# A change to a kernel

A Trainium2 kernel in raw Bass. Each change is traced through the code before it is run; then its result is given, and at the end why.

## The inputs

From the reference program:

~~~python
D_MODEL = 1024
BATCH = 1
SEQ = 512
DEPTH = 2
N_MIXERS = 4
DN_ALPHA = (2.0 * DEPTH) ** 0.25
DN_BETA = (8.0 * DEPTH) ** -0.25
LN_EPS = 1e-5
GDN_HEADS = 8
GDN_DK = D_MODEL // GDN_HEADS
GDN_DV = D_MODEL // GDN_HEADS
GDN_CONV = 4
GDN_CHUNK = 64
RET_HEADS = 4
RET_DK = D_MODEL // RET_HEADS
RET_DV = 2 * D_MODEL // RET_HEADS
RET_CHUNK = 128
RET_ROPE_BASE = 10000.0
GMLP_CHUNK = 128
GMLP_WIDTH = 2 * D_MODEL
GMLP_GROUPS = 8
SB_HEADS = 16
SB_DH = D_MODEL // SB_HEADS
SB_BLOCK = 128
FFN_HIDDEN = ((8 * D_MODEL // 3 + 255) // 256) * 256
FFN_CONV = 3
F32 = jnp.float32
DEPTH_2 = 1
HG_HEADS = 4
HG_HD = 128
HG_WIDTH = HG_HEADS * HG_HD
HG_CHUNK = 64
NSA_HEADS = 8
NSA_KV_HEADS = 2
NSA_HD = 64
NSA_GROUP = NSA_HEADS // NSA_KV_HEADS
NSA_WIDTH = NSA_HEADS * NSA_HD
NSA_KV_WIDTH = NSA_KV_HEADS * NSA_HD
N_BRANCH = 3
CMP_BLOCK = 32
CMP_STRIDE = 16
CMP_HIDDEN = 256
SLC_BLOCK = 64
SLC_TOPK = 16
SLC_Q_CHUNK = 64
WIN = 512
WIN_Q_BLOCK = 128
ROPE_DIM = NSA_HD // 4
def setup_inputs(seed=0):
    out = dict(first_inputs(seed))
    for name, value in second_inputs(seed + 1).items():
        if name != "x":
            out[name + "_2"] = value
    return out
def setup_inputs(seed=0):
    import zlib
    import numpy as np
    out = dict(_drawn_inputs(seed))
    spreads = {}
    factors = {'cond_b': 8.0,
     'ada_b': 4.429,
     'ffn_conv_b': 8.0,
     'gdn_norm_w': 8.0,
     'norm1_g_2': 6.833,
     'hg_norm_g_2': 22.073,
     'q_norm_g_2': 93.804,
     'k_norm_g_2': 30.593,
     'pe_cmp_2': 200.0,
     'norm2_g_2': 20.198,
     'conv_b_2': 20.775}
    for name, (base, spread) in spreads.items():
        noise = np.random.default_rng([zlib.crc32(name.encode()), seed]).standard_normal(out[name].shape)
        drawn = base * np.exp(spread * noise) if base else spread * noise
        out[name] = __import__('jax').numpy.asarray(drawn.astype(out[name].dtype))
    for name, factor in factors.items():
        out[name] = (out[name] * factor).astype(out[name].dtype)
    return out
~~~

## The kernel

This version passes the check below. Parts that the changes do not touch are left out, as marked.

~~~python
from contextlib import ExitStack
import numpy as np
import concourse.bass as bass
from concourse import mybir
ACT = mybir.ActivationFunctionType
ALU = mybir.AluOpType
F32 = mybir.dt.float32
I32 = mybir.dt.int32
AX = mybir.AxisListType.X
P = 128
D = 1024
T = 512
KC = D // P
NT = T // P
TH = T // 2
# ... lines 16 to 19 left out
FC = FF // P
GH = 8
RH, RDK, RDV = 4, 256, 512
# ... lines 23 to 28 left out
SLOTS = 3
SLOT = 4096
# ... lines 31 to 34 left out
    def tick(self, *name):
        self.n += 1
        if name:
            self.plan[(self.engine, *name)] = self.n
        return 1
    def mark(self, *name):
        self.plan[(self.engine, *name)] = self.n
# ... lines 42 to 72 left out
def program(nc, dr, out, plan):
    loads = load_order()
    load_at = {key: n for n, key in enumerate(loads)}
    with ExitStack() as ctx:
# ... lines 77 to 80 left out
        B = [ctx.enter_context(nc.psum_tensor(f"bank{i}", [P, 512], F32)) for i in range(8)]
        B4 = [b[:, :].rearrange("p (i c) -> p i c", c=P) for b in B]
        pe_done, act_done, dve_done, pool_done = (sem(n) for n in ("pe_done", "act_done", "dve_done", "pool_done"))
        ring_full = [sem(f"ring_full{s}") for s in range(SLOTS)]
# ... lines 85 to 92 left out
        PE, AC, DV, PO = (Steps(plan, e) for e in ("pe", "act", "dve", "pool"))
        DONE = {"pe": pe_done, "act": act_done, "dve": dve_done, "pool": pool_done}
        def at(*name):
            return plan.get(name, 1)
        ring = sb("ring", [P, SLOTS, SLOT])
        XT = sb("XT", [P, KC, T])
        HT = sb("HT", [P, KC, T])
        arena = sb("arena", [P, 26000])
# ... lines 101 to 107 left out
        mod1 = sb("mod1", [P, 3, 48])
# ... lines 109 to 115 left out
        wab = sb("wab", [P, KC, 64])
# ... lines 117 to 119 left out
        def region(offset, *shape):
            size = int(np.prod(shape))
            v = arena[:, offset:offset + size]
            if len(shape) == 2:
                v = v.rearrange("p (a b) -> p a b", b=shape[1])
            if len(shape) == 3:
                v = v.rearrange("p (a b c) -> p a b c", b=shape[1], c=shape[2])
            return v
# ... lines 128 to 131 left out
        def begin(eng, me, stage):
            n = stages.index(stage) if stage in stages else (stages.append(stage) or len(stages) - 1)
            if n and eng is not None:
                for other, steps in (("pe", PE), ("act", AC), ("dve", DV), ("pool", PO)):
                    v = plan.get((other, "end", stages[n - 1]), 0)
                    if v:
                        eng.wait_ge(DONE[other], v)
        def slot_of(pe, key):
            n = load_at[key]
            pe.wait_ge(ring_full[n % SLOTS], 16 * (n // SLOTS + 1))
            return ring[:, n % SLOTS, :]
# ... lines 143 to 146 left out
        def used(key):
            PE.mark("used", load_at[key])
# ... lines 149 to 206 left out
        squares = [region(19456 + n * T, T) for n in range(2)]
        rstd = region(18944, T)
        mean2 = region(18432, T)
        x_sum, sq_sum = mean2, rstd
        def pe_residual(pe, tag, key_of, kc, src, per_load, has_mean, has_squares=True):
            begin(pe, "pe", tag)
            for n in range(KC):
                w = units(pe, key_of(n // per_load), kc)
                bank = B[n % 2]
                if n >= 2:
                    pe.wait_ge(dve_done, at("dve", tag, "res", n - 2))
                for k in range(kc):
                    last = nc.tensor.matmul(bank[:, :], w[:, n % per_load, k, :], src(k), start=(k == 0), stop=(k == kc - 1))
                last.then_inc(pe_done, PE.tick(tag, "proj", n))
                if n % per_load == per_load - 1:
                    used(key_of(n // per_load))
            pe_sums(pe, tag, KC - 1, has_mean, has_squares)
        def pe_sums(pe, tag, last_chunk, has_mean, has_squares):
            if has_mean:
                pe.wait_ge(dve_done, at("dve", tag, "x_sum", KC - 2))
                nc.tensor.matmul(B[2][:, :], ones[:, 1, :], x_sum, start=True, stop=False)
            if has_squares:
                pe.wait_ge(dve_done, at("dve", tag, "sq_sum", KC - 2))
                nc.tensor.matmul(B[3][:, :], ones[:, 1, :], sq_sum, start=True, stop=False)
            if has_mean:
                pe.wait_ge(dve_done, at("dve", tag, "res", last_chunk))
                nc.tensor.matmul(B[2][:, :], ones[:, 1, :], XT[:, last_chunk, :], start=False, stop=True)
            if has_squares:
                pe.wait_ge(act_done, at("act", tag, "square", KC - 1))
                nc.tensor.matmul(B[3][:, :], ones[:, 1, :], squares[(KC - 1) % 2], start=False, stop=True)\
                    .then_inc(pe_done, PE.tick(tag, "sums", KC - 1))
            PE.mark("end", tag)
        def act_residual(act, tag):
            begin(act, "act", tag)
            for n in range(KC):
                act.wait_ge(dve_done, at("dve", tag, "res", n))
                if n >= 2:
                    act.wait_ge(dve_done, at("dve", tag, "sq_sum", max(n - 2, 1)))
                nc.scalar.activation(squares[n % 2], XT[:, n, :], ACT.Square).then_inc(act_done, AC.tick(tag, "square", n))
            AC.mark("end", tag)
# ... lines 247 to 255 left out
        def pe_up(pe, i):
# ... lines 257 to 268 left out
            def m1(j):
                A11, A12, A21, A22, Bg, Bx = operands(j)
# ... lines 271 to 273 left out
            def m2(j):
                A11, A12, A21, A22, Bg, Bx = operands(j)
                pe.wait_ge(act_done, at("act", tag, "m1", j))
                product(j, "M2", Bg[:, 0:TH], A12, HT[:, 4:8, 0:TH], False, 4 if j == 0 else None)
            def m7(j):
                A11, A12, A21, A22, Bg, Bx = operands(j)
# ... lines 280 to 285 left out
            def rest(j):
                A11, A12, A21, A22, Bg, Bx = operands(j)
                S1, S2, S4 = up_S[j % 2]
                pe.wait_ge(dve_done, at("dve", tag, "S1", j))
                product(j, "M5", Bg[:, TH:T], S1, up_T[0], True)
                pe.wait_ge(act_done, at("act", tag, "m7", j))
                if j == 0:
                    pe.wait_ge(dve_done, at("dve", tag, "T4"))
                product(j, "M4", Bx[:, 0:TH], A22, up_T[3], False)
                if j >= 2:
                    pe.wait_ge(dve_done, at("dve", tag, "U2", j - 2))
                pe.wait_ge(dve_done, at("dve", tag, "S4", j))
                product(j, "M6", Bx[:, TH:T], S2, up_T[1], True)
                pe.wait_ge(dve_done, at("dve", tag, "t", j))
                product(j, "M3", Bg[:, TH:T], S4, HT[:, 4:8, TH:T], False)
# ... lines 301 to 316 left out
        def pe_down(pe, i, has_mean, has_squares=True):
# ... lines 318 to 326 left out
            for p in range(KC // 2):
                wa, wb = (slot_of(pe, ("down", i, 2 * p + n))[:, 0:FC * P].rearrange("p (k n) -> p k n", n=P) for n in range(2))
                Bg, Bx = B[p % 2], B[4 + p % 2]
# ... lines 330 to 366 left out
        def act_down(act, i, has_squares=True):
            tag = f"down{i}"
            begin(None, None, tag)
            def square(m):
                act.wait_ge(dve_done, at("dve", tag, "res", ORDER[m]))
                if m >= 2:
                    act.wait_ge(dve_done, at("dve", tag, "sq_sum", max(m - 2, 1)))
                nc.scalar.activation(squares[m % 2], XT[:, ORDER[m], :], ACT.Square).then_inc(act_done, AC.tick(tag, "square", m))
# ... lines 375 to 390 left out
        def down_weights(dve, i, p):
            tag = f"down{i}"
            wa, wb = (ring[:, load_at[("down", i, 2 * p + n)] % SLOTS, 0:FC * P].rearrange("p (k n) -> p k n", n=P) for n in range(2))
            A11, A12, A21, A22 = wa[:, 0:KH2, :], wa[:, KH2:FC, :], wb[:, 0:KH2, :], wb[:, KH2:FC, :]
            def first():
# ... lines 396 to 398 left out
                nc.vector.tensor_tensor(dn_S1, A21, A22, ALU.add).then_inc(dve_done, DV.tick(tag, "S1", p))
                nc.vector.tensor_tensor(A21, A11, A21, ALU.subtract).then_inc(dve_done, DV.tick(tag, "S3", p))
# ... lines 401 to 404 left out
                nc.vector.tensor_tensor(dn_S2, dn_S1, A11, ALU.subtract).then_inc(dve_done, DV.tick(tag, "S2", p))
# ... lines 406 to 409 left out
                nc.vector.tensor_tensor(dn_S4, A12, dn_S2, ALU.subtract).then_inc(dve_done, DV.tick(tag, "S4", p))
# ... lines 411 to 413 left out
        def dve_down(dve, i, gate, mi, has_mean, has_squares=True):
            tag = f"down{i}"
            g = mod1 if mi < 2 else mod
            n_sum = [0]
            def add(n, half, src, gated, name=None):
                cols = (slice(0, TH), slice(TH, T), slice(0, T))[half]
                x = XT[:, n, cols]
                if half == 2:
                    x = x.rearrange("p (a t) -> p a t", a=2)
                ins = nc.vector.scalar_tensor_tensor(out=x, in0=src, scalar=g[:, mi, gate + n:gate + n + 1], in1=x, op0=ALU.mult, op1=ALU.add)
                ins.then_inc(dve_done, DV.tick(tag, *name) if name else DV.tick())
            def taken(n):
                m = n_sum[0]
                n_sum[0] += 1
                if has_mean and 0 < m < KC - 1:
                    dve.wait_ge(dve_done, DV.n)
                    nc.vector.tensor_tensor(x_sum, XT[:, ORDER[0], :] if m == 1 else x_sum, XT[:, n, :], ALU.add)\
                        .then_inc(dve_done, DV.tick(tag, "x_sum", m))
            for p in range(KC // 2):
                Bg, Bx, a, b = B[p % 2], B[4 + p % 2], 2 * p, 2 * p + 1
# ... lines 434 to 461 left out
                nc.vector.tensor_tensor(up_U2, B[6][:, 0:TH], up_m1[0], ALU.add).then_inc(dve_done, DV.tick(tag, "U2", p))
# ... lines 463 to 470 left out
                dve.wait_ge(pe_done, at("pe", tag, "M3", p))
# ... lines 472 to 484 left out
        ORDER = (1, 0, 3, 2, 5, 4, 7, 6)
# ... lines 486 to 488 left out
        dn_T2 = region(13312, KH2, TH)
        dn_S1, dn_S2, dn_S4 = region(16128, KH2, P), region(21504, KH2, P), region(21504 + KH2 * P, KH2, P)
# ... lines 491 to 497 stand in the diff
                        part()
                dve.wait_ge(pe_done, at("pe", tag, "proj", n))
                nc.vector.scalar_tensor_tensor(out=XT[:, n, :], in0=B[n % 2][:, :], scalar=g[:, i, gate + n:gate + n + 1],
                                               in1=XT[:, n, :], op0=ALU.mult, op1=ALU.add)\
                    .then_inc(dve_done, DV.tick(tag, "res", n))
                if has_mean and 0 < n < KC - 1:
                    dve.wait_ge(dve_done, DV.n)
                    nc.vector.tensor_tensor(x_sum, XT[:, 0, :] if n == 1 else x_sum, XT[:, n, :], ALU.add)\
                        .then_inc(dve_done, DV.tick(tag, "x_sum", n))
                if has_squares:
                    dve_square_sum(dve, tag, n)
            DV.mark("end", tag)
        def dve_square_sum(dve, tag, n):
            if 0 < n < KC - 1:
                dve.wait_ge(act_done, at("act", tag, "square", n))
                if n > 1:
                    dve.wait_ge(dve_done, at("dve", tag, "sq_sum", n - 1))
                nc.vector.tensor_tensor(sq_sum, squares[0] if n == 1 else sq_sum, squares[n % 2], ALU.add)\
                    .then_inc(dve_done, DV.tick(tag, "sq_sum", n))
        def dve_combine(dve, which, i, sc, sh, scaled):
            g, b, m1 = lnp[:, which, :, 0], lnp[:, which, :, 1], mod1[:, i, sc:sc + KC]
            nc.vector.tensor_tensor(comb_v[:, 0, :], g, m1, ALU.mult).then_inc(dve_done, DV.tick())
# ... lines 520 to 604 left out
        def dve_weights(dve, i, j):
            tag = f"up{i}"
            n = load_at[("up", i, j // 2)]
            w = ring[:, n % SLOTS, :].rearrange("p (u k n) -> p u k n", u=4, k=KC)
            u = 2 * (j % 2)
            A11, A12, A21, A22 = w[:, u, 0:4, :], w[:, u, 4:8, :], w[:, u + 1, 0:4, :], w[:, u + 1, 4:8, :]
            S1, S2, S4 = up_S[j % 2]
            def first():
                dve.wait_ge(ring_full[n % SLOTS], 16 * (n // SLOTS + 1))
                if j >= 2:
                    dve.wait_ge(pe_done, at("pe", tag, "M3", j - 2))
                nc.vector.tensor_tensor(S1, A21, A22, ALU.add).then_inc(dve_done, DV.tick(tag, "S1", j))
                nc.vector.tensor_tensor(A21, A11, A21, ALU.subtract).then_inc(dve_done, DV.tick(tag, "S3", j))
            def second():
                dve.wait_ge(dve_done, at("dve", tag, "S1", j))
                nc.vector.tensor_tensor(S2, S1, A11, ALU.subtract).then_inc(dve_done, DV.tick(tag, "S2", j))
                dve.wait_ge(dve_done, at("dve", tag, "S2", j))
                nc.vector.tensor_tensor(S4, A12, S2, ALU.subtract).then_inc(dve_done, DV.tick(tag, "S4", j))
            return first, second
# ... lines 624 to 627 left out
                nc.vector.tensor_tensor(dn_T1, HR[:, 0:KH2, :], HL[:, 0:KH2, :], ALU.subtract).then_inc(dve_done, DV.tick(tag, "T1"))
# ... lines 629 to 631 left out
                    nc.vector.tensor_tensor(HR[:, k, :], HR[:, KH2:FC, :][:, k, :], HR[:, k, :], ALU.subtract).then_inc(dve_done, DV.tick(tag, "T3", n))
            else:
                dve.wait_ge(dve_done, at("dve", tag, "T1"))
                nc.vector.tensor_tensor(dn_T2, HR[:, KH2:FC, :], dn_T1, ALU.subtract).then_inc(dve_done, DV.tick(tag, "T2"))
                dve.wait_ge(dve_done, at("dve", tag, "T2"))
                nc.vector.tensor_tensor(dn_T4a, HL[:, KH2:KH2 + 5, :], dn_T2[:, 0:5, :], ALU.subtract).then_inc(dve_done, DV.tick())
                nc.vector.tensor_tensor(dn_T4b, HL[:, KH2 + 5:FC, :], dn_T2[:, 5:KH2, :], ALU.subtract).then_inc(dve_done, DV.tick(tag, "T4"))
        def dve_up(dve, i):
# ... lines 640 to 643 left out
            nc.vector.tensor_tensor(up_T[0], HR[:, 0:4, :], HL[:, 0:4, :], ALU.subtract).then_inc(dve_done, DV.tick(tag, "T1"))
            dve.wait_ge(act_done, at("act", norm, "modulated", 7))
            nc.vector.tensor_tensor(up_T[2], HR[:, 4:8, :], HR[:, 0:4, :], ALU.subtract).then_inc(dve_done, DV.tick(tag, "T3"))
            dve.wait_ge(dve_done, at("dve", tag, "T1"))
            nc.vector.tensor_tensor(up_T[1], HR[:, 4:8, :], up_T[0], ALU.subtract).then_inc(dve_done, DV.tick(tag, "T2"))
            dve.wait_ge(dve_done, at("dve", tag, "T2"))
            nc.vector.tensor_tensor(up_T[3], HL[:, 4:8, :], up_T[1], ALU.subtract).then_inc(dve_done, DV.tick(tag, "T4"))
            def finish_sums(j):
                Bg, Bx, u = B[j % 2], B[2 + j % 2], ffn_u[:, j % 2, :]
# ... lines 653 to 677 left out
            for j in range(FC + 1):
                if j < FC:
                    Bg, Bx = B[j % 2], B[2 + j % 2]
                    first, second = dve_weights(dve, i, min(j + 1, FC - 1))
# ... lines 682 to 708 left out
                    nc.vector.tensor_tensor(up_U2, Bx[:, TH:T], up_m1[j % 2], ALU.add).then_inc(dve_done, DV.tick(tag, "U2", j))
# ... lines 710 to 941 left out
        def act_gdn(act):
# ... lines 943 to 982 left out
            def square(h, u):
                act.wait_ge(act_done, at("act", "gdn", "silu", h, u))
                if h:
                    act.wait_ge(pe_done, at("pe", "gdn", "sums", h - 1, u))
                nc.scalar.activation(G[("s1", "s2")[u]], G[("qs", "ks")[u]], ACT.Square).then_inc(act_done, AC.tick("gdn", "sq", h, u))
# ... lines 988 to 998 left out
            def gate(h):
# ... lines 1000 to 1057 left out
        def dve_conv4(dve, h, u, j0=0, j1=4):
            out_, src = G[("cq", "ck", "cv")[u]], B[u % 2]
# ... lines 1060 to 1073 left out
        def dve_gdn(dve):
# ... lines 1075 to 1148 left out
            def gated(h):
                dve.wait_ge(act_done, at("act", "gdn", "oc", h))
                nc.vector.tensor_tensor(OT_g[:, h, :], OT_g[:, h, :], G["zs"], ALU.mult).then_inc(dve_done, DV.tick("gdn", "gated", h))
# ... lines 1152 to 1238 left out
        OT_r = region(0, 16, T)
        o = 16 * T
        R = {}
# ... lines 1242 to 1244 left out
        ret_G = region(o, 4, T); o += 4 * T
# ... lines 1246 to 1252 left out
        ret_m1 = [sel[:, 2 * a:2 * a + 2, :].rearrange("p i c -> p (i c)") for a in range(2)]
        ret_m7 = [sel[:, 4 + 2 * a:6 + 2 * a, :].rearrange("p i c -> p (i c)") for a in range(2)]
        def ret_banks(kind, h):
            return 4 - 4 * (h % 2) if kind == "qk" else 4 * (h % 2)
        def ret_places(kind, h, a):
            Z = ret_banks(kind, h)
            if kind == "v":
                lo, hi = B[Z + a], B[Z + 2 + a]
                return lo[:, 0:TH], lo[:, TH:T], hi[:, 0:TH], hi[:, TH:T]
            row, next_row = B[Z + 2 * a], B[Z + 2 * a + 1]
            return row[:, 0:TH], next_row[:, 0:TH], row[:, TH:T], next_row[:, TH:T]
        def ret_part(kind, h, a):
            n = load_at[("ret_" + kind, h)]
            slot = ring[:, n % SLOTS, :]
            if kind == "v":
                w = slot.rearrange("p (k n) -> p k n", k=KC)
                lo, hi = slice(2 * a, 2 * a + 2), slice(4 + 2 * a, 6 + 2 * a)
# ... lines 1270 to 1275 stand in the diff
                pe.wait_ge(dve_done, at("dve", "ret", "o_sum", h))
                nc.tensor.matmul(B[4 - 4 * (h % 2)][:, :], ones[:, 2, :], ret_ss, start=True, stop=True).then_inc(pe_done, PE.tick("ret", "mean", h))
            def variance(h):
                pe.wait_ge(dve_done, at("dve", "ret", "sq_sum", h))
                nc.tensor.matmul(B[5 - 4 * (h % 2)][:, :], ones[:, 2, :], ret_ss, start=True, stop=True)\
                    .then_inc(pe_done, PE.tick("ret", "var", h))
            def product(kind, h, a, name, out_, A, X, cols, first, fresh=True, inputs=None):
                for k in range(4):
                    if inputs is not None:
                        wait_input(pe, "norm1", inputs + k)
                    flag = first and fresh and k == 0
# ... lines 1287 to 1292 left out
            def products(kind, h):
# ... lines 1294 to 1335 left out
                for a in range(2):
                    pe.wait_ge(dve_done, at("dve", "ret", "S4", kind, h, 1 if kind == "v" else a))
                    pe.wait_ge(dve_done, at("dve", "ret", "U2" if kind == "v" else "t", kind, h, a))
# ... lines 1339 to 1341 left out
            for h in range(RH):
# ... lines 1343 to 1345 left out
                for j in range(NT):
                    for c, (kk, qq) in enumerate((("k1", "q1"), ("k2", "q2"))):
                        last = nc.tensor.matmul(B[X + j][:, 0:T - j * P], R[kk][:, j * P:(j + 1) * P], R[qq][:, j * P:T],
# ... lines 1349 to 1356 left out
                        last = nc.tensor.matmul(B[X + c][:, j * P:T], ret_V[:, j, c * P:(c + 1) * P], ret_P[:, j, 0:T - j * P],
                                                start=(j == 0), stop=(j == NT - 1))
                    last.then_inc(pe_done, PE.tick("ret", "o", h, c))
# ... lines 1360 to 1367 stand in the diff
            def third_sums(kind, h):
                n = load_at[("ret_" + kind, h)]
                dve.wait_ge(ring_full[n % SLOTS], 16 * (n // SLOTS + 1))
                for a in range(2):
                    A11, A12, A21, A22 = ret_part(kind, h, a)
                    nc.vector.tensor_tensor(A21, A11, A21, ALU.subtract).then_inc(dve_done, DV.tick("ret", "S3", kind, h, a))
            def other_sums(kind, h):
                for a in range(2):
                    A11, A12, A21, A22 = ret_part(kind, h, a)
                    dve.wait_ge(dve_done, at("dve", "ret", "S3", kind, h, a))
                    dve.wait_ge(pe_done, at("pe", "ret", "M7", kind, h, 1 if kind == "v" else a))
                    nc.vector.tensor_tensor(A21, A22, A21, ALU.subtract).then_inc(dve_done, DV.tick("ret", "S2", kind, h, a))
                for a in range(2):
                    A11, A12, A21, A22 = ret_part(kind, h, a)
                    dve.wait_ge(dve_done, at("dve", "ret", "S2", kind, h, a))
                    nc.vector.tensor_tensor(A11, A11, A21, ALU.add).then_inc(dve_done, DV.tick("ret", "S1", kind, h, a))
                for a in range(2):
                    A11, A12, A21, A22 = ret_part(kind, h, a)
                    nc.vector.tensor_tensor(A12, A12, A21, ALU.subtract).then_inc(dve_done, DV.tick("ret", "S4", kind, h, a))
            def partial(kind, h):
                for a in range(2):
                    dve.wait_ge(pe_done, at("pe", "ret", "M5", kind, h, a))
                    dve.wait_ge(act_done, at("act", "ret", "m7", kind, h, a))
                    nc.vector.tensor_tensor(ret_m7[a], ret_places(kind, h, a)[2], ret_m7[a], ALU.add)\
                        .then_inc(dve_done, DV.tick("ret", "t", kind, h, a))
            def quarters(kind, h):
                for a in range(2):
                    c11, c21, c12, c22 = ret_places(kind, h, a)
# ... lines 1396 to 1398 left out
                    nc.vector.tensor_tensor(ret_m1[a], c22, ret_m1[a], ALU.add).then_inc(dve_done, DV.tick("ret", "U2", kind, h, a))
# ... lines 1400 to 1420 left out
            def centred(h):
# ... lines 1422 to 1426 left out
                for c in range(1, 4):
                    dve.wait_ge(act_done, at("act", "ret", "sq", h, c))
                    dve.wait_ge(dve_done, DV.n)
                    nc.vector.tensor_tensor(ret_ss, R["sq0"] if c == 1 else ret_ss, R[f"sq{c % 2}"], ALU.add)\
                        .then_inc(dve_done, DV.tick("ret", "sq_sum", h))
                    DV.mark("ret", "sq_taken", h, c)
            def scaled(h):
                dve.wait_ge(act_done, at("act", "ret", "std", h))
                for c in range(4):
                    nc.vector.tensor_tensor(OT_r[:, 4 * h + c, :], OT_r[:, 4 * h + c, :], R["rs"], ALU.mult).then_inc(dve_done, DV.tick())
            def gated(h):
                dve.wait_ge(dve_done, DV.n)
                for c in range(4):
                    last = nc.vector.tensor_tensor(OT_r[:, 4 * h + c, :], OT_r[:, 4 * h + c, :], ret_G[:, c, :], ALU.mult)
                last.then_inc(dve_done, DV.tick("ret", "out", h))
            third_sums("qk", 0)
            dve.wait_ge(act_done, at("act", "norm1", "modulated", 7))
            nc.vector.tensor_tensor(ret_T[2], HR[:, 4:8, :], HR[:, 0:4, :], ALU.subtract).then_inc(dve_done, DV.tick("ret", "T3"))
            nc.vector.tensor_tensor(ret_T[0], HR[:, 0:4, :], HL[:, 0:4, :], ALU.subtract).then_inc(dve_done, DV.tick("ret", "T1"))
            dve.wait_ge(dve_done, at("dve", "ret", "T1"))
# ... lines 1447 to 1460 stand in the diff
                    scaled(h - 1)
                partial("v", h)
                third_sums("g", h)
                if h:
                    gated(h - 1)
# ... lines 1466 to 1473 left out
                other_sums("g", h)
                partial("g", h)
# ... lines 1476 to 1493 stand in the diff
            for h in range(RH):
                for n, a, b in ((0, "q1", "q2"), (2, "k1", "k2")):
# ... lines 1496 to 1498 left out
                    nc.gpsimd.tensor_tensor(R[a], R["ta"], R["tc"], ALU.subtract)
                    nc.gpsimd.tensor_tensor(R[b], R["tb"], R["td"], ALU.add)\
# ... lines 1501 to 1507 stand in the diff
                for a in range(2):
                    act.wait_ge(pe_done, at("pe", "ret", name, kind, h, a))
                    if before is not None:
                        act.wait_ge(dve_done, at("dve", "ret", "c", *before, a))
                    src, dst = (ret_places(kind, h, a)[0], ret_m1[a]) if name == "M1" else (ret_places(kind, h, a)[1], ret_m7[a])
                    nc.scalar.activation(dst, src, ACT.Copy).then_inc(act_done, AC.tick("ret", name.lower(), kind, h, a))
            def squares_of(h):
                for c in range(4):
# ... lines 1516 to 1518 left out
                    nc.scalar.activation(R[f"sq{c % 2}"], OT_r[:, 4 * h + c, :], ACT.Square).then_inc(act_done, AC.tick("ret", "sq", h, c))
            def root(h):
                act.wait_ge(pe_done, at("pe", "ret", "var", h))
                act_rsqrt(act, R["rs"], B[5 - 4 * (h % 2)][:, :], 5).then_inc(act_done, AC.tick("ret", "std", h))
            keep("M1", "qk", 0, None)
            keep("M7", "qk", 0, None)
            for h in range(RH):
# ... lines 1526 to 1531 left out
                for a in range(2):
                    act.wait_ge(pe_done, at("pe", "ret", "M2", "v", h, a))
                    nc.scalar.activation(ret_V[:, a, 0:TH], B[Y + a][:, 0:TH], ACT.Copy).then_inc(act_done, AC.tick("ret", "v", h, a))
                keep("M7", "v", h, ("qk", h))
                keep("M1", "g", h, ("v", h))
                keep("M7", "g", h, ("v", h))
                for u in range(4):
# ... lines 1539 to 1541 left out
                    nc.scalar.activation(ret_G[:, u, :], B[Y + u][:, :], ACT.Silu).then_inc(act_done, AC.tick("ret", "gate", h, u))
                for c in range(4):
                    act.wait_ge(pe_done, at("pe", "ret", "o", h, c))
# ... lines 1545 to 1553 stand in the diff
        QH = region(o, HH, T); o += HH * T
        KH = region(o, HH, T); o += HH * T
        BH = region(o, HH, T); o += HH * T
# ... lines 1557 to 1568 left out
        AHEAD = 3 * KC
        HG_SLOTS = 18
        FILL_TO = [96, 132, 168, KC * len(UNITS)]
        def fill_to(h, s):
            first = FILL_TO[h - 1] if h else AHEAD
# ... lines 1574 to 1728 left out
        def dve_hg(dve):
# ... lines 1730 to 1737 left out
            for h in range(HH):
                q, k = QH[:, h, :], KH[:, h, :]
                def diff(h, t):
# ... lines 1741 to 1751 left out
                    elif kind == "level":
                        s = LEVELS[x]
                        lo, up = halves(b, x)
# ... lines 1755 to 1897 left out
        def half(g):
# ... lines 1899 to 2137 left out
        def _(pe):
# ... lines 2139 to 2161 left out
            pe_residual(pe, "gdn_out", lambda l: ("gdn_out", l), KC, lambda k: OT_g[:, k, :], 4, True)
            begin(None, None, "norm0"); PE.mark("end", "norm0")
            pe_up(pe, 0)
# ... lines 2165 to 2171 stand in the diff
            begin(None, None, "norm3"); PE.mark("end", "norm3")
            begin(None, None, "norm4")
            pe_squares(pe, "norm4")
            pe_hg(pe)
            pe_nsa(pe)
            pe_residual(pe, "mix_out", lambda l: ("mix_out", l), KC, lambda k: GH_[:, k, :] if k < HH else HT[:, k, :], 4, False)
            begin(None, None, "norm5"); PE.mark("end", "norm5")
# ... lines 2179 to 2181 left out
        def _(sp):
            for n, key in enumerate(loads):
                if n == SLOTS:
                    for l in range(1, 4):
                        sp.dma_start(first_ada[l - 1], dr["w"]["ada"][0][l]).then_inc(first_ada_in[l - 1], 16)
                    sp.dma_start(XT[:, :, :], dr["xT"]).then_inc(x_in, 16)
                if n >= SLOTS and (loads[n - SLOTS][0] == "ada" or loads[n - SLOTS] == ("cond", 1)):
                    sp.wait_ge(dve_done, at("dve", "used", n - SLOTS))
                elif n >= SLOTS:
                    sp.wait_ge(pe_done, at("pe", "used", n - SLOTS))
                    if loads[n - SLOTS][0] == "down":
                        sp.wait_ge(dve_done, at("dve", "used", n - SLOTS))
                src = dr["w"][key[0]]
                for x in key[1:]:
                    src = src[x]
                sp.dma_start(ring[:, n % SLOTS, 0:src.shape[-1]], src).then_inc(ring_full[n % SLOTS], 16)
        @block.scalar
        def _(act):
# ... lines 2200 to 2206 left out
            for name, dst in (("wab", wab), ("gvec", gvec), ("sel", sel[0:GH]), ("gconv", gconv), ("ident", ident), ("causal", causal),
# ... lines 2208 to 2212 left out
            act_residual(act, "gdn_out")
            act_layer_norm(act, "norm0", "gdn_out", True)
            act_up(act, 0)
# ... lines 2216 to 2222 stand in the diff
            act_layer_norm(act, "norm3", "down1", False)
            act_rms(act, "norm4", "norm4")
            nc.scalar.activation(small[:, 4:8], lbl[:, 0, :], ACT.Exp).then_inc(act_done, AC.tick())
# ... lines 2226 to 2228 left out
            act_residual(act, "mix_out")
            act_rms(act, "norm5", "mix_out")
            act_up(act, 2)
            act_down(act, 2, False)
            for n in ORDER:
                act.wait_ge(dve_done, at("dve", "down2", "res", n))
                act.dma_start(out[:, n, :], XT[:, n, :]).then_inc(stored, 16)
            act.wait_ge(stored, 16 * KC)
        @block.vector
        def _(dve):
            dve.wait_ge(vectors_in, 16 * N_VECTORS)
            n = load_at[("cond", 1)]
            dve.wait_ge(ring_full[n % SLOTS], 16 * (n // SLOTS + 1))
# ... lines 2242 to 2258 left out
            nc.vector.tensor_tensor(lbl[:, 0, :], lbl[:, 0, :], small[:, 48:52], ALU.subtract).then_inc(dve_done, DV.tick())
            nc.vector.tensor_tensor(lbl[:, 1, :], lbl[:, 1, :], small[:, 48:52], ALU.subtract).then_inc(dve_done, DV.tick())
            dve_residual(dve, "gdn_out", 16, 0, True)
            dve_layer_norm(dve, "norm0", "gdn_out", 0, 0, 32, 24, True)
            dve_up(dve, 0)
# ... lines 2264 to 2270 stand in the diff
            dve_layer_norm(dve, "norm3", "down1", 3, 2, 8, 0, False)
            dve_rms(dve, "norm4", 4, 8, 0, True)
            dve_hg(dve)
            dve_nsa(dve)
            dve_residual(dve, "mix_out", 16, 2, False)
# ... lines 2276 to 2323 left out
    last = np.arange(NCMP) * CS + CB - 1
# ... lines 2325 to 2346 left out
def cols(v):
    return v.reshape(-1, P).T
def layout(x):
# ... lines 2350 to 2365 left out
    for half in range(2):
# ... lines 2367 to 2395 left out
    ups = [x["ffn_up"][0], x["ffn_up"][1], x["w_up_2"][0]]
# ... lines 2397 to 2404 left out
    hq, hf, hi, hg, nq = (w[:, 512 * n:512 * (n + 1)] for n in range(5))
# ... lines 2406 to 2434 left out
~~~

## The check

Each version is built for the chip and then run in the instruction-level simulator with its race detector on. The run must end, and the outputs must be finite and agree with the reference within bounds. A version can fail by a data race, a semaphore race, a deadlock, NaN or inf, wrong values, a read of memory that it has not written, or a refusal by the build. The simulator fills memory that was never written with NaN and refuses most reads of bytes that still belong to an earlier tile. The race detector takes semaphore waits and drains, with what follows from them, as order. Queue order serves between TensorE's matmuls and transposes, except in the row-tile case below; on another engine it does not order a compute instruction's write after an earlier compute instruction's read, whatever the distance. It also counts as data races, when nothing orders them, two engines on one PSUM bank and 32-partition quadrant, reads included; two matmuls from different row tiles of one tiling mode into one bank and quadrant; and two Pool instructions in which different Q7 cores both read or both write the same 16 partitions, the cores being counted from each operand's start partition. A wait on an engine's compute instruction covers its earlier compute instructions. Most reads of SBUF or PSUM bytes last written under another tensor's name are refused, padding included.

## Change 1, to the kernel above

~~~diff
--- before.py
+++ after.py
@@ -491,7 +491,7 @@
         def dve_residual(dve, tag, gate, i, has_mean, has_squares=True):
             begin(dve, "dve", tag)
             g = mod1 if i < 2 else mod
-            ups = {"gdn_out": 0, "ret_out": 1, "mix_out": 2}
+            ups = {"gdn_out": 0, "mix_out": 2}
             for n in range(KC):
                 if n == KC - 1 and tag in ups:
                     for part in dve_weights(dve, ups[tag], 0):
@@ -1270,6 +1270,212 @@
                 return w[:, lo, 0:TH], w[:, hi, 0:TH], w[:, lo, TH:T], w[:, hi, TH:T]
             w = slot.rearrange("p (u k n) -> p u k n", u=4, k=KC)
             return w[:, 2 * a, 0:4, :], w[:, 2 * a, 4:8, :], w[:, 2 * a + 1, 0:4, :], w[:, 2 * a + 1, 4:8, :]
+        out_T1, out_T3, out_T2, out_T4 = (region(n, 8, TH) for n in (21504, 23552, 10240, 13824))
+        out_S1 = [region(8192 + 1024 * n, 8, P) for n in range(2)]
+        out_m1 = ret_m1 + ret_m7
+        out_m7 = [wab[:, 4 * n:4 * n + 4, :].rearrange("p k c -> p (k c)") for n in range(2)]
+        out_banks = [(B[4], B[7]), (B[5], B[0]), (B[6], B[1]), (B[4], B[7])]
+        def out_quarters(p):
+            n = load_at[("ret_out", p)]
+            w = ring[:, n % SLOTS, :].rearrange("p (u k n) -> p u k n", u=2, k=16)
+            return w[:, 0, 0:8, :], w[:, 0, 8:16, :], w[:, 1, 0:8, :], w[:, 1, 8:16, :]
+        def pe_out(pe, p, name, fresh=True):
+            A11, A12, A21, A22 = out_quarters(p)
+            Bg, Bx = out_banks[p]
+            if name == "M1":
+                slot_of(pe, ("ret_out", p))
+                if p < 3:
+                    pe.wait_ge(act_done, at("act", "ret", "gate", RH - 1, 3))
+                else:
+                    pe.wait_ge(dve_done, at("dve", "ret_out", "res", 0))
+                out_, w, x, first = Bg[:, 0:TH], A11, OT_r[:, 0:8, 0:TH], True
+            elif name == "M5":
+                pe.wait_ge(dve_done, at("dve", "ret_out", "T1"))
+                pe.wait_ge(dve_done, at("dve", "ret_out", "S1", p))
+                pe.wait_ge(act_done, at("act", "ret_out", "m1", p))
+                if p >= 2:
+                    pe.wait_ge(dve_done, at("dve", "ret_out", "c11", p))
+                out_, w, x, first = Bg[:, TH:T], out_S1[p % 2], out_T1, True
+            elif name == "M2":
+                pe.wait_ge(act_done, at("act", "ret_out", "m1", p))
+                out_, w, x, first = Bg[:, 0:TH], A12, OT_r[:, 8:16, 0:TH], False
+            elif name == "M7":
+                pe.wait_ge(dve_done, at("dve", "ret_out", "T3", 1))
+                pe.wait_ge(dve_done, at("dve", "ret_out", "S3", p))
+                if p == 3:
+                    pe.wait_ge(dve_done, at("dve", "ret_out", "res", 0))
+                out_, w, x, first = Bx[:, 0:TH], A21, out_T3, True
+            elif name == "M4":
+                pe.wait_ge(dve_done, at("dve", "ret_out", "T4", 1))
+                pe.wait_ge(act_done, at("act", "ret_out", "m7", p))
+                out_, w, x, first = Bx[:, 0:TH], A22, out_T4, False
+            elif name == "M6":
+                pe.wait_ge(dve_done, at("dve", "ret_out", "T2", 1))
+                pe.wait_ge(dve_done, at("dve", "ret_out", "S2", p))
+                out_, w, x, first = Bx[:, TH:T], A11, out_T2, True
+            else:
+                pe.wait_ge(dve_done, at("dve", "ret_out", "S4", p))
+                pe.wait_ge(dve_done, at("dve", "ret_out", "t", p))
+                out_, w, x, first = Bg[:, TH:T], A12, OT_r[:, 8:16, TH:T], False
+            for k in range(8):
+                if name == "M2" and p == 0 and k >= 4:
+                    pe.wait_ge(dve_done, at("dve", "ret", "out", RH - 1, k - 4))
+                last = nc.tensor.matmul(out_, w[:, k, :], x[:, k, :], start=(first and fresh and k == 0), stop=(k == 7),
+                                        skip_group_check=not (first and fresh))
+            last.then_inc(pe_done, PE.tick("ret_out", name, p))
+            if name == "M3":
+                used(("ret_out", p))
+        def pe_ret_out(pe):
+            begin(None, None, "ret_out")
+            for p in range(3):
+                pe_out(pe, p, "M2")
+            for name in ("M7", "M4", "M6", "M3"):
+                pe_out(pe, 0, name)
+            for name in ("M7", "M4", "M6", "M3"):
+                pe_out(pe, 1, name)
+            for name in ("M5", "M7", "M4", "M6"):
+                pe_out(pe, 2, name)
+            pe_out(pe, 3, "M1")
+            pe_out(pe, 2, "M3")
+            for name in ("M2", "M5", "M7", "M4", "M6", "M3"):
+                pe_out(pe, 3, name)
+            pe_sums(pe, "ret_out", ORDER[-1], True, True)
+        def act_keep_out(act, name, p):
+            act.wait_ge(pe_done, at("pe", "ret_out", name, p))
+            if name == "M1":
+                if p == 0:
+                    act.wait_ge(dve_done, at("dve", "ret", "c", "g", RH - 1, 1))
+                nc.scalar.activation(out_m1[p], out_banks[p][0][:, 0:TH], ACT.Copy).then_inc(act_done, AC.tick("ret_out", "m1", p))
+            else:
+                if p >= 2:
+                    act.wait_ge(dve_done, at("dve", "ret_out", "bt", p - 2))
+                nc.scalar.activation(out_m7[p % 2], out_banks[p][1][:, 0:TH], ACT.Copy).then_inc(act_done, AC.tick("ret_out", "m7", p))
+        def act_ret_out(act):
+            begin(None, None, "ret_out")
+            def square(m):
+                act.wait_ge(dve_done, at("dve", "ret_out", "res", ORDER[m]))
+                if m >= 2:
+                    act.wait_ge(dve_done, at("dve", "ret_out", "sq_sum", max(m - 2, 1)))
+                nc.scalar.activation(squares[m % 2], XT[:, ORDER[m], :], ACT.Square).then_inc(act_done, AC.tick("ret_out", "square", m))
+            for p in range(4):
+                if p:
+                    square(2 * p - 2)
+                    square(2 * p - 1)
+                act_keep_out(act, "M7", p)
+                if p == 2:
+                    act_keep_out(act, "M1", 3)
+            square(KC - 2)
+            square(KC - 1)
+            AC.mark("end", "ret_out")
+        def out_first(dve, p):
+            A11, A12, A21, A22 = out_quarters(p)
+            n = load_at[("ret_out", p)]
+            dve.wait_ge(ring_full[n % SLOTS], 16 * (n // SLOTS + 1))
+            if p >= 2:
+                dve.wait_ge(pe_done, at("pe", "ret_out", "M5", p - 2))
+            nc.vector.tensor_tensor(out_S1[p % 2], A21, A22, ALU.add).then_inc(dve_done, DV.tick("ret_out", "S1", p))
+        def out_third(dve, p):
+            A11, A12, A21, A22 = out_quarters(p)
+            nc.vector.tensor_tensor(A21, A11, A21, ALU.subtract).then_inc(dve_done, DV.tick("ret_out", "S3", p))
+        def out_second(dve, p):
+            A11, A12, A21, A22 = out_quarters(p)
+            dve.wait_ge(pe_done, at("pe", "ret_out", "M1", p))
+            dve.wait_ge(dve_done, at("dve", "ret_out", "S3", p))
+            nc.vector.tensor_tensor(A11, out_S1[p % 2], A11, ALU.subtract).then_inc(dve_done, DV.tick("ret_out", "S2", p))
+        def out_fourth(dve, p):
+            A11, A12, A21, A22 = out_quarters(p)
+            dve.wait_ge(pe_done, at("pe", "ret_out", "M2", p))
+            dve.wait_ge(dve_done, at("dve", "ret_out", "S2", p))
+            nc.vector.tensor_tensor(A12, A12, A11, ALU.subtract).then_inc(dve_done, DV.tick("ret_out", "S4", p))
+        def out_tokens(dve, name, part):
+            lo, hi = slice(4 * part, 4 * part + 4), slice(8 + 4 * part, 12 + 4 * part)
+            L, R_ = OT_r[:, :, 0:TH], OT_r[:, :, TH:T]
+            if name == "T3":
+                nc.vector.tensor_tensor(out_T3[:, lo, :], R_[:, hi, :], R_[:, lo, :], ALU.subtract).then_inc(dve_done, DV.tick("ret_out", "T3", part))
+            elif name == "T2":
+                nc.vector.tensor_tensor(out_T2[:, lo, :], R_[:, hi, :], out_T1[:, lo, :], ALU.subtract)\
+                    .then_inc(dve_done, DV.tick("ret_out", "T2", part))
+            else:
+                dve.wait_ge(dve_done, at("dve", "ret_out", "T2", part))
+                nc.vector.tensor_tensor(out_T4[:, lo, :], L[:, hi, :], out_T2[:, lo, :], ALU.subtract)\
+                    .then_inc(dve_done, DV.tick("ret_out", "T4", part))
+        def dve_ret_out(dve):
+            tag = "ret_out"
+            begin(None, None, tag)
+            n_sum = [0]
+            def add(n, half, src, name=None):
+                cols = (slice(0, TH), slice(TH, T), slice(0, T))[half]
+                x = XT[:, n, cols]
+                if half == 2:
+                    x = x.rearrange("p (a t) -> p a t", a=2)
+                nc.vector.scalar_tensor_tensor(out=x, in0=src, scalar=mod1[:, 1, 16 + n:17 + n], in1=x, op0=ALU.mult, op1=ALU.add)\
+                    .then_inc(dve_done, DV.tick(tag, *name) if name else DV.tick())
+            def taken(n):
+                m = n_sum[0]
+                n_sum[0] += 1
+                if 0 < m < KC - 1:
+                    dve.wait_ge(dve_done, DV.n)
+                    nc.vector.tensor_tensor(x_sum, XT[:, ORDER[0], :] if m == 1 else x_sum, XT[:, n, :], ALU.add)\
+                        .then_inc(dve_done, DV.tick(tag, "x_sum", m))
+            def c11(p):
+                dve.wait_ge(pe_done, at("pe", tag, "M2", p))
+                add(2 * p, 0, out_banks[p][0][:, 0:TH], ("c11", p))
+            def partial(p):
+                dve.wait_ge(pe_done, at("pe", tag, "M5", p))
+                dve.wait_ge(act_done, at("act", tag, "m7", p))
+                nc.vector.tensor_tensor(out_m7[p % 2], out_banks[p][0][:, TH:T], out_m7[p % 2], ALU.add).then_inc(dve_done, DV.tick(tag, "t", p))
+                dve.wait_ge(dve_done, DV.n)
+                add(2 * p + 1, 1, out_m7[p % 2], ("bt", p))
+            def rest(p):
+                Bg, Bx = out_banks[p]
+                a, b, U2 = 2 * p, 2 * p + 1, out_m1[p]
+                dve.wait_ge(pe_done, at("pe", tag, "M6", p))
+                dve.wait_ge(act_done, at("act", tag, "m1", p))
+                nc.vector.tensor_tensor(U2, Bx[:, TH:T], U2, ALU.add).then_inc(dve_done, DV.tick(tag, "U2", p))
+                add(b, 0, Bx[:, 0:TH])
+                dve.wait_ge(dve_done, DV.n)
+                add(b, 2, U2.rearrange("p (a t) -> p a t", a=1).to_broadcast([P, 2, TH]), ("res", b))
+                add(a, 1, U2)
+                taken(b)
+                dve.wait_ge(pe_done, at("pe", tag, "M3", p))
+                dve.wait_ge(dve_done, DV.n)
+                add(a, 1, Bg[:, TH:T], ("res", a))
+                taken(a)
+            out_tokens(dve, "T3", 1)
+            out_tokens(dve, "T2", 1)
+            out_tokens(dve, "T4", 1)
+            out_first(dve, 2)
+            out_third(dve, 2)
+            c11(0)
+            out_fourth(dve, 0)
+            out_second(dve, 2)
+            c11(1)
+            out_fourth(dve, 1)
+            c11(2)
+            out_fourth(dve, 2)
+            partial(0)
+            rest(0)
+            dve_square_sum(dve, tag, 0)
+            dve_square_sum(dve, tag, 1)
+            partial(1)
+            rest(1)
+            dve_square_sum(dve, tag, 2)
+            dve_square_sum(dve, tag, 3)
+            out_first(dve, 3)
+            out_third(dve, 3)
+            partial(2)
+            out_second(dve, 3)
+            rest(2)
+            c11(3)
+            out_fourth(dve, 3)
+            dve_square_sum(dve, tag, 4)
+            dve_square_sum(dve, tag, 5)
+            partial(3)
+            for part in dve_weights(dve, 1, 0):
+                part()
+            rest(3)
+            dve_square_sum(dve, tag, 6)
+            DV.mark("end", tag)
         def pe_ret(pe):
             begin(None, None, "ret")
             def mean(h):
@@ -1360,8 +1566,13 @@
                 if h + 1 < RH:
                     pe.wait_ge(act_done, at("act", "ret", "gate", h, 3))
                     products("qk", h + 1)
+            pe_out(pe, 0, "M1")
             mean(RH - 1)
+            pe_out(pe, 1, "M1")
+            pe_out(pe, 2, "M1")
             variance(RH - 1)
+            pe_out(pe, 0, "M5", False)
+            pe_out(pe, 1, "M5", False)
             PE.mark("end", "ret")
         def dve_ret(dve):
             HL, HR = HT[:, :, 0:TH], HT[:, :, TH:T]
@@ -1447,14 +1658,14 @@
             nc.vector.tensor_tensor(ret_T[1], HR[:, 4:8, :], ret_T[0], ALU.subtract).then_inc(dve_done, DV.tick("ret", "T2"))
             dve.wait_ge(dve_done, at("dve", "ret", "T2"))
             nc.vector.tensor_tensor(ret_T[3], HL[:, 4:8, :], ret_T[1], ALU.subtract).then_inc(dve_done, DV.tick("ret", "T4"))
-            begin(dve, "dve", "ret")
+            begin(None, None, "ret")
             dve.wait_ge(ret_tables_in, 32)
             other_sums("qk", 0)
+            third_sums("v", 0)
             partial("qk", 0)
             quarters("qk", 0)
             for h in range(RH):
                 X = 4 - 4 * (h % 2)
-                third_sums("v", h)
                 rope(h)
                 other_sums("v", h)
                 if h:
@@ -1476,18 +1687,40 @@
                 if h + 1 < RH:
                     third_sums("qk", h + 1)
                 quarters("g", h)
+                if h == RH - 1:
+                    out_first(dve, 0)
+                    nc.vector.tensor_tensor(out_T1, OT_r[:, 0:8, TH:T], OT_r[:, 0:8, 0:TH], ALU.subtract).then_inc(dve_done, DV.tick("ret_out", "T1"))
+                    out_third(dve, 0)
+                    out_first(dve, 1)
                 for c in range(1, 4):
                     dve.wait_ge(act_done, at("act", "ret", "o", h, c))
                     dve.wait_ge(dve_done, DV.n)
                     nc.vector.tensor_tensor(ret_ss, OT_r[:, 4 * h, :] if c == 1 else ret_ss, OT_r[:, 4 * h + c, :], ALU.add)\
                         .then_inc(dve_done, DV.tick("ret", "o_sum", h))
+                if h == RH - 1:
+                    out_third(dve, 1)
+                    out_tokens(dve, "T3", 0)
+                    dve.wait_ge(dve_done, at("dve", "ret_out", "T1"))
+                    out_tokens(dve, "T2", 0)
                 centred(h)
                 if h + 1 < RH:
                     other_sums("qk", h + 1)
+                    third_sums("v", h + 1)
                     partial("qk", h + 1)
                     quarters("qk", h + 1)
-            scaled(RH - 1)
-            gated(RH - 1)
+            dve.wait_ge(dve_done, DV.n)
+            for c in range(4):
+                nc.vector.tensor_tensor(OT_r[:, 4 * RH - 4 + c, :], OT_r[:, 4 * RH - 4 + c, :], ret_G[:, c, :], ALU.mult)\
+                    .then_inc(dve_done, DV.tick("ret", "gated", RH - 1))
+            out_second(dve, 0)
+            out_second(dve, 1)
+            out_tokens(dve, "T4", 0)
+            dve.wait_ge(act_done, at("act", "ret", "std", RH - 1))
+            dve.wait_ge(dve_done, at("dve", "ret", "gated", RH - 1))
+            for c in range(4):
+                nc.vector.tensor_tensor(OT_r[:, 4 * RH - 4 + c, :], OT_r[:, 4 * RH - 4 + c, :], R["rs"], ALU.mult)\
+                    .then_inc(dve_done, DV.tick("ret", "out", RH - 1, c))
+            dve.wait_ge(dve_done, DV.n)
             DV.mark("end", "ret")
         def pool_ret(pool):
             begin(pool, "pool", "ret")
@@ -1501,7 +1734,7 @@
                         .then_inc(pool_done, PO.tick("ret", "ropeq" if n == 0 else "rope", h))
             PO.mark("end", "ret")
         def act_ret(act):
-            begin(act, "act", "ret")
+            begin(None, None, "ret")
             act.dma_start(ret_cos, dr["ret_cos"]).then_inc(ret_tables_in, 16)
             act.dma_start(ret_sin, dr["ret_sin"]).then_inc(ret_tables_in, 16)
             def keep(name, kind, h, before):
@@ -1545,9 +1778,14 @@
                     nc.scalar.activation(OT_r[:, 4 * h + c, :], B[X + c][:, :], ACT.Copy).then_inc(act_done, AC.tick("ret", "o", h, c))
                 if h + 1 < RH:
                     keep("M1", "qk", h + 1, ("g", h))
+                else:
+                    act_keep_out(act, "M1", 0)
                 squares_of(h)
                 if h + 1 < RH:
                     keep("M7", "qk", h + 1, ("g", h))
+                else:
+                    act_keep_out(act, "M1", 1)
+                    act_keep_out(act, "M1", 2)
                 root(h)
             AC.mark("end", "ret")
         o = 0
@@ -2165,7 +2403,7 @@
             pe_down(pe, 0, True)
             begin(None, None, "norm1"); PE.mark("end", "norm1")
             pe_ret(pe)
-            pe_residual(pe, "ret_out", lambda l: ("ret_out", l), 16, lambda k: OT_r[:, k, :], 2, True)
+            pe_ret_out(pe)
             begin(None, None, "norm2"); PE.mark("end", "norm2")
             pe_up(pe, 1)
             pe_down(pe, 1, True)
@@ -2216,7 +2454,7 @@
             act_down(act, 0)
             act_layer_norm(act, "norm1", "down0", True)
             act_ret(act)
-            act_residual(act, "ret_out")
+            act_ret_out(act)
             act_layer_norm(act, "norm2", "ret_out", True)
             act_up(act, 1)
             act_down(act, 1)
@@ -2264,7 +2502,7 @@
             dve_down(dve, 0, 40, 0, True)
             dve_layer_norm(dve, "norm1", "down0", 1, 1, 8, 0, True)
             dve_ret(dve)
-            dve_residual(dve, "ret_out", 16, 1, True)
+            dve_ret_out(dve)
             dve_layer_norm(dve, "norm2", "ret_out", 2, 1, 32, 24, True)
             dve_up(dve, 1)
             dve_down(dve, 1, 40, 1, True)
~~~

### Trace

1. Hunks in order.
   - `dve_residual`: drops "ret_out" from `ups`.
   - New block: `pe_out`, `act_ret_out`, `dve_ret_out` and helpers. They use arena regions 8192, 10240, 13824, 21504 and 23552, reuse `sel` and `wab`, use banks B4/B7, B5/B0, B6/B1, B4/B7, and sum in B2/B3.
   - `pe_ret` tail: adds M1 of p 0-2 and M5 of p 0-1 around the last mean and variance.
   - `dve_ret`: drops `begin`, moves `third_sums("v", ...)` earlier, adds S and T sums in the last head, and applies the gate before `rs`.
   - `act_ret`: drops `begin` and adds three M1 copies.
   - Three calls replaced.

2. Algebra. `out_quarters` gives A11, A12 from u=0 and A21, A22 from u=1. T1=B12-B11, T2=B22-T1, T3=B22-B12, T4=B21-T2; S1=A21+A22, S2=S1-A11, S3=A11-A21, S4=A12-S2. Outputs: c11=M1+M2, c21=U2+M7+M4, c22=U2+M7+M5, c12=U2+M5+M3, with U2=M1+M6. `add` places these into XT chunks a=2p and b=2p+1. The identity holds.

3. `has_written` bits. For p=0, M1 starts B4, and M5 runs with `fresh` False into columns 256-511. Those bits are clear, so it overwrites, and M2 still adds onto M1. For p=2, M2 precedes M5, and M5's start only clears bits, after `c11` is waited on. M6's start in Bx follows M4, which is finished with columns 0-255. By the Trainium skill's PSUM page, `first_mm` clears bits and keeps data, so every sum is right.

4. Banks in the last head. For h=3, X=0: o lies in B0-B3, mean in B0, variance in B1. The gate copies finish before M1, by `at("act", "ret", "gate", RH - 1, 3)`. M7(1) in B0 waits on T3 part 1, queued after `centred` and after the DVE wait on "std". That also frees B1 for M7(2).

5. Later banks. M1(3) into B4 waits on "res" 0, the last read of B4 in `rest(0)`; M7(3) into B7 waits on the same. M3(p) waits on S4, issued after `c11(p)`, and on "t". M5(3) waits on `c11` 3. No two engines meet in a bank.

6. Could the stages deadlock? `rest(0)` needs M6 and M3, which need S2, S4 and t of p=0, all queued earlier. sq_sum 1 needs square 1, which needs res 0. `partial(1)` needs m7 1, after square 1 on ACT. `out_first(3)` needs the load that replaces ret_out 0, freed by `used` at M3(0). Square 2 needs sq_sum 1. `dve_weights(dve, 1, 0)` needs the slot freed at M3(1). No cycle appears.

7. Sums. ORDER is (1,0,3,2,5,4,7,6). x_sum m=1 adds chunks 1 and 0, and m=6 adds chunk 7. `pe_sums` adds ORDER[-1]=6 after "res" 6. Square 7 uses `squares[1]`, as `pe_sums` reads. The count agrees.

8. Weights in place. S3 overwrites A21 after S1 reads it; the unchanged `dve_weights` has the same in-place form, where the writer is itself a reader of those bytes. S2 overwrites A11 after the wait on M1, and S4 overwrites A12 after M2. `out_first(2)` rewrites `out_S1[0]`: PE is covered by M5(0), and the DVE read in `out_second(0)` by the `DV.n` wait closing `dve_ret`.

9. Operand readiness. M2(0) for k>=4 waits on "out" of chunk k-4, chunks 12-15. T1 and T3 part 0 read heads 0-2; these finished before `partial("g", 3)`, on whose tick the PE's M3 and then `quarters` depend. T3 part 1 follows the `DV.n` wait. Gate before `rs` commutes up to rounding.

10. The dropped `begin` calls. DVE already waits on "modulated" 7 of norm1. The cos/sin DMA from ACT loses its wait on the other engines; the norm1 body is left out, so this stays undecided. Moved `third_sums("v", h + 1)` waits on its own `ring_full`, and the load is freed by the previous head's v.

11. What lies under the new regions? `OT_r` ends at 8192 and `o = 16 * T` starts there. The printed R names are q1, q2, k1, k2, ta, tb, tc, td, sq0, sq1, rs: eleven. If each takes 512 words, `ret_G = region(o, 4, T)` begins at 8192+5632=13824 and ends at 15872. `out_T4` is `region(13824, 8, TH)`, the same range. The layout lines are left out, but the offsets fit: `out_S1` covers four tiles, `out_T2` the next four, and three (sq0, sq1, rs) are skipped.

12. Is the write of T4 part 0 ordered after the gate's reads? The last-head gate reads `ret_G[:, c, :]` in four DVE instructions ticked "gated". Then come `out_second(dve, 0)`, `out_second(dve, 1)` and `out_tokens(dve, "T4", 0)`. Part 0 writes chunks 0-3, words 13824-14847, which are `ret_G` c=0 and c=1.

13. The waits between: `out_second` waits on PE M1 p and on DVE S3 p, both S3 ticks older than the gate. M1 waits only on its slot and ACT's gate copy. T4 waits on "T2" part 0, ticked before `centred`. The wait `at("dve", "ret", "gated", RH - 1)` comes after T4. So no semaphore covers the gate's reads before T4's write. The check says queue order on this engine does not order a write after an earlier read, whatever the distance. Unlike step 8, T4 does not itself read these bytes. T4 part 1 is safe, behind the final `DV.n` wait.

14. Remaining places. `out_T1` and `out_T3` fill 21504-25599, the size of four ret_T tiles, whose last product is done by `quarters("g", 3)`. `out_m7` in `wab` is 4*64=256 words and is written long after gdn. ACT's m7 for p>=2 waits on "bt" of p-2. These hold on the printed lines.

15. Weighing. Arithmetic, banks and progress all close. The one opening is T4 part 0 written over `ret_G` while only queue order stands behind the gate's reads; it rests on the inferred offset 13824. With that layout it is met on every schedule, so a data race is forecast. The undecided cos/sin DMA would fail in the same way.

Verdict before the run: it fails with a data race (chance of passing: 35 in 100).

### Result

The version passed the check. It also gave the right result on a Trainium2 chip.

## Why change 1 passed

A near version failed with a data race:

~~~text
RaceCondition: Single-core race (core 0)
READ(arena) without proper synchronization with prior op WRITE(arena) which is DVE instruction #1419, but this READ is only synchronized with DVE instructions through #1418.
Prior Instruction I-14680 : DVE TensorTensor wait:S[dve_done]>=1322 out=[dt.float32@arena_set+6144:[[26000, 128], [1, 512]]] in=[dt.float32@arena_set+6144:[[26000, 128], [1, 512]], dt.float32@arena_set+15872:[[26000, 128], [1, 512]]] op=AluOpType.mult  update:S[dve_done]++1
[cut]
~~~

From that version to this one:

~~~diff
--- before.py
+++ after.py
@@ -1711,9 +1711,11 @@
             dve.wait_ge(dve_done, DV.n)
             for c in range(4):
-                nc.vector.tensor_tensor(OT_r[:, 4 * RH - 4 + c, :], OT_r[:, 4 * RH - 4 + c, :], ret_G[:, c, :], ALU.mult).then_inc(dve_done, DV.tick())
+                nc.vector.tensor_tensor(OT_r[:, 4 * RH - 4 + c, :], OT_r[:, 4 * RH - 4 + c, :], ret_G[:, c, :], ALU.mult)\
+                    .then_inc(dve_done, DV.tick("ret", "gated", RH - 1))
             out_second(dve, 0)
             out_second(dve, 1)
             out_tokens(dve, "T4", 0)
             dve.wait_ge(act_done, at("act", "ret", "std", RH - 1))
+            dve.wait_ge(dve_done, at("dve", "ret", "gated", RH - 1))
             for c in range(4):
                 nc.vector.tensor_tensor(OT_r[:, 4 * RH - 4 + c, :], OT_r[:, 4 * RH - 4 + c, :], R["rs"], ALU.mult)\
~~~

The easiest break was the last head's double scaling. The gate loop writes `OT_r[:, 4 * RH - 4 + c, :]`, and the `R["rs"]` loop reads and rewrites it on the same engine.

In the near version only `at("act", "ret", "std", RH - 1)` stood directly before the second loop; the waits inside `out_second` and `out_tokens`, between the loops, name ticks older than the gate. The message names the gate multiply writing arena+6144 (chunk 12, 12*512) as DVE #1419, with its reader synchronized only through #1418. The reading instruction is cut, but the only wait that the repair adds stands before the `rs` loop, and there the c=0 multiply is the one that reads chunk 12. The "std" wait follows variance, hence earlier vector work, and cannot cover the later gate.

Here each gate write ticks `("ret", "gated", RH - 1)`. `tick` overwrites the plan entry, so `dve.wait_ge(dve_done, at("dve", "ret", "gated", RH - 1))` awaits the fourth tick and covers all four writes.

The deciding rule comes from the stated check and the message: a same-engine read on VectorE needs a wait or an explicit drain after the write. The Trainium skill's VectorE page agrees that DRAIN does not make such a read safe. This version gave the right result on a chip; the near one was not run there.

T4 does not overwrite what the gate reads: the message puts `ret_G` c=0 at 15872, exactly where `out_T4` ends (13824+2048).

The trace in hindsight. Step 11 went wrong: "If each takes 512 words, `ret_G = region(o, 4, T)` begins at 8192+5632=13824". `ret_V` (4*512 words, between `R` and `ret_G`) was left out of the count, and that guess became the finding in steps 12, 13 and 15. The message's operand at 15872 shows 7680 words after 8192, fifteen tiles' worth, so `ret_G` and `out_T4` only touch. No printed line before the run established an overlap; the printed lines gave only `out_T4`'s end, 13824+8*256=15872.

Step 13 quoted the "gated" wait but only as too late for T4. Step 9 called gate before `rs` a rounding matter and never tested the write of `OT_r` against its next read. The two printed loops and that wait settle it. Step 15's "met on every schedule" fell with the offset, and the cos/sin DMA it paired as a second failure raised no race in the passing run.

To carry over. When a change splits a scaling into two in-place vector passes with other work between, check that a wait before the second pass reaches the last tick of the first. Do not found an overlap on an offset counted from only the visible names.
